# A change to a kernel

A Trainium2 kernel in raw Bass. Each change is traced through the code before it is run; then its result is given, and at the end why.

## The inputs

From the reference program:

~~~python
D_MODEL = 1024
BATCH = 1
SEQ = 256
DEPTH = 2
CHUNK = 64
Q_BLOCK = 128
HEAD_DIM = 64
D_MIX = D_MODEL
RET_HEADS = 6
RET_DIM = HEAD_DIM
DSA_HEADS = 5
DSA_DIM = HEAD_DIM
IDX_HEADS = 4
IDX_DIM = 64
DSA_TOPK_MAX = 256
DIFF_HEADS = 5
DIFF_QK_DIM = HEAD_DIM // 2
DIFF_V_DIM = 2 * DIFF_QK_DIM
D_RET = RET_HEADS * RET_DIM
D_DSA = DSA_HEADS * DSA_DIM
D_DIFF = DIFF_HEADS * DIFF_V_DIM
D_FF = 2816
N_BUCKETS = 32
MAX_DISTANCE = 128
N_BIAS_HEADS = DSA_HEADS + DIFF_HEADS
ROPE_BASE = 10000.0
LN_EPS = 1e-5
HEAD_NORM_EPS = 1e-6
DEEPNORM_ALPHA = (2 * DEPTH) ** 0.25
DEEPNORM_BETA = (8 * DEPTH) ** -0.25
IN_SPLITS = (D_RET, D_RET, D_RET, D_RET,
             D_DSA, D_DSA, D_DSA,
             IDX_HEADS * IDX_DIM, IDX_DIM, IDX_HEADS,
             2 * DIFF_HEADS * DIFF_QK_DIM, 2 * DIFF_HEADS * DIFF_QK_DIM, D_DIFF)
V_SEGMENTS = (2, 6, 12)
N_IN = sum(IN_SPLITS)
kernel_name = "hymba_style_retention_dsa_diffattn_macaron_deepnorm"
def setup_inputs(seed: int = 0) -> dict:
    key = jax.random.key(seed)
    ks = jax.random.split(key, 14)
    f32 = jnp.float32
    nrm = lambda k, shape: jax.random.normal(k, shape, f32)
    col_scale = jnp.concatenate([
        jnp.full((n,), DEEPNORM_BETA if i in V_SEGMENTS else 1.0, f32) for i, n in enumerate(IN_SPLITS)])
    return {
        "x": nrm(ks[0], (BATCH, SEQ, D_MODEL)),
        "w_in": nrm(ks[1], (DEPTH, D_MODEL, N_IN)) * (D_MODEL ** -0.5) * col_scale,
        "w_out": nrm(ks[2], (DEPTH, D_MIX, D_MODEL)) * (D_MIX ** -0.5) * DEEPNORM_BETA,
        "ffn1_wg": nrm(ks[3], (DEPTH, D_MODEL, D_FF)) * (D_MODEL ** -0.5),
        "ffn1_wu": nrm(ks[4], (DEPTH, D_MODEL, D_FF)) * (D_MODEL ** -0.5) * DEEPNORM_BETA,
        "ffn1_wd": nrm(ks[5], (DEPTH, D_FF, D_MODEL)) * (D_FF ** -0.5) * DEEPNORM_BETA,
        "ffn2_wg": nrm(ks[6], (DEPTH, D_MODEL, D_FF)) * (D_MODEL ** -0.5),
        "ffn2_wu": nrm(ks[7], (DEPTH, D_MODEL, D_FF)) * (D_MODEL ** -0.5) * DEEPNORM_BETA,
        "ffn2_wd": nrm(ks[8], (DEPTH, D_FF, D_MODEL)) * (D_FF ** -0.5) * DEEPNORM_BETA,
        "ln_g": 1.0 + 0.02 * nrm(ks[9], (DEPTH, 3, D_MODEL)),
        "ln_b": 0.02 * nrm(ks[10], (DEPTH, 3, D_MODEL)),
        "diff_lambda": 0.1 * nrm(ks[11], (DEPTH, 4, DIFF_QK_DIM)),
        "diff_subln_g": 1.0 + 0.02 * nrm(ks[12], (DEPTH, DIFF_V_DIM)),
        "rel_bias": 0.2 * nrm(ks[13], (N_BUCKETS, N_BIAS_HEADS)),
    }
def setup_inputs(seed=0):
    import zlib
    import numpy as np
    out = dict(_drawn_inputs(seed))
    spreads = {}
    factors = {'diff_subln_g': 8.0}
    for name, (base, spread) in spreads.items():
        noise = np.random.default_rng([zlib.crc32(name.encode()), seed]).standard_normal(out[name].shape)
        drawn = base * np.exp(spread * noise) if base else spread * noise
        out[name] = __import__('jax').numpy.asarray(drawn.astype(out[name].dtype))
    for name, factor in factors.items():
        out[name] = (out[name] * factor).astype(out[name].dtype)
    return out
~~~

## The kernel

This version passes the check below. Parts that the changes do not touch are left out, as marked.

~~~python
from contextlib import ExitStack
import concourse.bass as bass
from concourse import mybir
F32 = mybir.dt.float32
F32R = mybir.dt.float32r
ALU = mybir.AluOpType
ACT = mybir.ActivationFunctionType
AX_X = mybir.AxisListType.X
P = 128
SEQ = 256
TT = SEQ // P
D = 1024
KT = D // P
DFF = 2816
FT = DFF // P
DEPTH = 2
HD = 64
RET_HEADS, DSA_HEADS, IDX_HEADS, DIFF_HEADS = 6, 5, 4, 5
D_RET, D_DSA, D_DIFF = RET_HEADS * HD, DSA_HEADS * HD, DIFF_HEADS * HD
TOPK = SEQ // 4
N_BUCKETS = 32
# ... lines 22 to 25 left out
UC = 256
# ... lines 27 to 40 left out
UNITS = [
# ... lines 42 to 49 left out
NU = len(UNITS)
# ... lines 51 to 57 stand in the diff
    2: [("F", 0), ("S", 0), ("S", 1)], 3: [("S", 2), ("S", 3)],
    4: [("S", 4), ("S", 5)], 5: [("S", 6), ("S", 7)],
# ... lines 60 to 66 left out
    13: [("T", 5), ("T", 6), ("S", 18), ("S", 19)],
    14: [("V", 5), ("V", 6), ("T", 7), ("T", 8), ("S", 20), ("S", 21)],
# ... lines 69 to 75 stand in the diff
DSA0 = DIFF0 + 2 * DIFF_HEADS
RET0 = DSA0 + DSA_HEADS
NEXP = 2 * DIFF_HEADS + DSA_HEADS
SLOT_FREED = {8: 1, 10: 2, 12: 3, 14: 4, 16: 5, 18: 6, 19: 7, 20: 8, 21: 9, 22: 10}
WO_TILES = [6, 7, 4, 5, 3, 2, 1, 0]
# ... lines 81 to 92 left out
def mixer_kernel(nc, x, w_in, w_out, ffn1_wg, ffn1_wu, ffn1_wd, ffn2_wg, ffn2_wu, ffn2_wd, ln_g, ln_b,
                 diff_lambda, diff_subln_g, rel_bias, c_ident, c_onehot, c_rot, c_decay, c_lambda, out):
    wg = [ffn1_wg, ffn2_wg]
    wu = [ffn1_wu, ffn2_wu]
    wd = [ffn1_wd, ffn2_wd]
    with ExitStack() as ctx:
        def sb(name, shape, dt=F32):
            return ctx.enter_context(nc.sbuf_tensor(name, shape, dt))
        def sem(name):
            return ctx.enter_context(nc.semaphore(name))
        xT_hi = sb("xT_hi", [P, KT, SEQ], F32R)
        xT_lo = sb("xT_lo", [P, KT, SEQ], F32R)
        resid = sb("resid", [P, TT, D])
        normed = sb("normed", [P, TT, D])
        raw_gu = sb("raw_gu", [P, 4, KT * UC])
        raw_wd = sb("raw_wd", [P, 2, 2, D])
        gu_hi = sb("gu_hi", [P, 2, KT * UC], F32R)
        gu_lo = sb("gu_lo", [P, 2, KT * UC], F32R)
# ... lines 111 to 124 left out
        stats = sb("stats", [P, TT, 2, 6])
# ... lines 126 to 131 stand in the diff
        iw = sb("iw", [P, TT, IDX_HEADS])
# ... lines 133 to 136 left out
        rqkT = sb("rqkT", [P, 6, SEQ])
        rot_swap = iqT
# ... lines 139 to 141 left out
        rg = sb("rg", [P, TT, D_RET])
        nbias = sb("nbias", [P, N_BIAS, SEQ])
        decay = sb("decay", [P, RET_HEADS, SEQ])
        rot = sb("rot", [P, 2, SEQ])
# ... lines 146 to 176 left out
        mixT_hi, mixT_lo = xT_hi, xT_lo
        mixed = normed
        ps = ctx.enter_context(nc.psum_tensor("ps", [P, 8, 512], F32))
        BANK_GU, BANK_S, BANK_T, BANK_O, BANK_RET = 0, 2, 4, 6, 4
# ... lines 181 to 191 stand in the diff
        bias_in = sem("bias_in")
        out_ready = sem("out_ready")
        out_done = sem("out_done")
        gu_hi_ready = sem("gu_hi_ready")
        gu_ready = sem("gu_ready")
# ... lines 197 to 200 left out
        taken_act = sem("taken_act")
        taken_dve = sem("taken_dve")
        th_ready = sem("th_ready")
        hid_ready = sem("hid_ready")
        y_ready = sem("y_ready")
# ... lines 206 to 212 stand in the diff
        s_mm = sem("s_mm")
# ... lines 214 to 218 left out
        nbias_sel_ready = sem("nbias_sel_ready")
# ... lines 220 to 226 stand in the diff
        retp_ready = sem("retp_ready")
        v_mm = sem("v_mm")
        o_taken = sem("o_taken")
        mixed_ready = sem("mixed_ready")
# ... lines 231 to 236 stand in the diff
        diag_ready = sem("diag_ready")
# ... lines 238 to 241 left out
        class Links:
            def __init__(self, eng, s):
                self.eng, self.s, self.n, self.base = eng, s, 0, 0
            def __call__(self, ins):
                self.n += 1
                ins.then_inc(self.s, 1)
                self.eng.wait_ge(self.s, self.base + self.n)
            def later(self, ins):
                self.n += 1
                ins.then_inc(self.s, 1)
# ... lines 252 to 255 left out
        def wd_count(l, g):
            return l * WD_LAYER + g + 1 + CREDIT
        def gu_landed(l, slot, uses):
            more = ODD_LOADS - 1 if slot == ODD_SLOT else 0
            return (l * (15 + more) + uses) * 16
        ODD_SLOT = (2 + ODD) % 4
        def ffn_slot(which, pair0):
            slot = (which + pair0) % 2
            gu_before = 0 if which == 0 else 6 + NU // 4 if slot == 0 else 5 + NU // 4
# ... lines 265 to 294 left out
        def _(sp):
            def load_gu_ffn(l, which, pair0, i):
                slot, _, _ = ffn_slot(which, pair0)
                last = FFN_GU[which] + 2 * pair0 - 3
                col = pair0 * UC + i * (2 * UC)
                sp.wait_ge(gu_ready, gu_count(l, last) + i * 4)
                for half, w in enumerate((wg[which], wu[which])):
# ... lines 302 to 307 stand in the diff
                sp.wait_ge(wd_ready, wd_count(l, last) + i * 4)
                sp.dma_start(raw_wd[:, slot, :, :],
                             wd[which][l].rearrange("(a b p) c -> p a b c", b=2, p=P)[:, bass.ds(pair0 + i * 2, 1), :, :]
                             .rearrange("p a b c -> p (a b) c")).then_inc(raw_wd_in[slot], 16)
            def load_mix(l, u):
# ... lines 313 to 315 left out
                sp.wait_ge(gu_ready, gu_count(l, before))
# ... lines 317 to 327 left out
            def load_wo(l, n):
                slot, _ = wo_slot(n)
                sp.wait_ge(wd_ready, wd_count(l, WO_WD + 2 * n - 3))
# ... lines 331 to 334 left out
            def ffn_pairs(l, which):
                with sp.Fori(0, (FT // 2 - 3) // 2) as i:
                    for pair0 in (2, 3):
                        load_gu_ffn(l, which, pair0, i)
                        load_wd_ffn(l, which, pair0, i)
# ... lines 340 to 349 stand in the diff
                    load_mix(l, u)
# ... lines 351 to 360 left out
            for t in range(TT):
                sp.wait_ge(out_ready, t + 1)
                sp.dma_start(out[0, t * P:(t + 1) * P, :], resid[:, t, :]).then_inc(out_done, 16)
            sp.wait_ge(out_done, 32)
            sp.wait_ge(diag_out, 32)
        @block.tensor
        def _(pe):
            def three(out_ap, a_hi, a_lo, b_hi, b_lo, start, stop, last=None):
                pe.matmul(out_ap, a_hi, b_hi, start=start, stop=False)
                pe.matmul(out_ap, a_hi, b_lo, start=False, stop=False)
# ... lines 371 to 378 stand in the diff
                return last
            def project_first(g2, a0, a1, step, norm):
                for k in range(KT):
                    xT_wait(norm, k)
# ... lines 383 to 386 left out
            def project_N(g2, first, width, cols, bank, col0):
                for t in range(TT):
                    for k in range(KT):
                        a = k * cols + first
                        tok = slice(t * P, (t + 1) * P)
                        last = three(ps[:, bank, col0 + t * width:col0 + (t + 1) * width],
                                     xT_hi[:, k, tok], xT_lo[:, k, tok],
                                     gu_hi[:, g2, a:a + width], gu_lo[:, g2, a:a + width], k == 0, k == KT - 1)
# ... lines 395 to 405 stand in the diff
                    last = project_first(b, 0, KT * P, P, norm)
# ... lines 407 to 422 left out
            def ffn_down(l, which, f0, i):
# ... lines 424 to 426 left out
                b = f0 % 2
# ... lines 428 to 435 stand in the diff
                            last.then_inc(xT_ps, 1)
# ... lines 437 to 442 left out
            def ffn(l, which):
                norm = 3 * l + 2 * which
# ... lines 445 to 456 left out
                        down(l, g, i, False, False, hid_hi[:, b, :], hid_lo[:, b, :])
# ... lines 458 to 464 stand in the diff
                bank = BANK_S + n % 2
# ... lines 466 to 586 left out
                        wo_down(l, n)
# ... lines 588 to 594 stand in the diff
                mixer(l)
# ... lines 596 to 600 left out
        def _(act):
            def hi_gu_ffn(l, which, f0, i):
                g = FFN_GU[which] + f0
                pair0, pos = f0 // 2, f0 % 2
                slot, before, _ = ffn_slot(which, pair0)
                for half in range(2):
                    more = ODD_LOADS - 1 if which == 1 and 2 * slot + half == ODD_SLOT else 0
                    act.wait_ge(raw_gu_in[2 * slot + half],
                                gu_landed(l, 2 * slot + half, before + pair0 // 2 + 1 + more) + i * 16)
                act.wait_ge(gu_used, gu_count(l, g - 2) + i * 4)
# ... lines 611 to 616 stand in the diff
                n = KT * UNITS[u][2]
                act.wait_ge(raw_gu_in[slot], gu_landed(l, slot, uses))
                act.wait_ge(gu_used, gu_count(l, g - 2))
                act.copy(gu_hi[:, g % 2, 0:n], raw_gu[:, slot, 0:n]).then_inc(gu_hi_ready, 1)
            def hi_wd_ffn(l, which, f0, i):
# ... lines 622 to 626 left out
                act.copy(wd_hi[:, g % 2, :], raw_wd[:, slot, pos, :]).then_inc(wd_hi_ready, 1)
            def hi_wd_mix(l, n):
                g = WO_WD + n
                slot, uses = wo_slot(n // 2)
# ... lines 631 to 634 left out
            def gate_tanh(l, which, f0, i):
# ... lines 636 to 638 left out
                act.activation(th[:, f0 % 2, :], ps[:, BANK_GU + g % 2, 0:SEQ], ACT.Tanh,
                               scale=0.5).then_inc(th_ready, 1)
            def ffn(l, which, next_units):
# ... lines 642 to 648 left out
                next_units(0)
# ... lines 650 to 657 stand in the diff
                    src = ps[:, BANKS_X[k // 2], (k % 2) * SEQ:(k % 2 + 1) * SEQ]
                    if lj is None:
                        ins = act.copy(x32[:, k % 4, :], src)
                    else:
                        c = lj * KT + k
                        ins = act.activation(x32[:, k % 4, :], src, ACT.Identity, bias=shiftT[:, c:c + 1],
                                             scale=gainT[:, c:c + 1])
                    ins.then_inc(x32_ready, 1)
            def evict(l, u):
                kind, _, cols, at = UNITS[u]
                g = MIX_GU + u
                bank = BANK_GU + g % 2
                act.wait_ge(gu_used, gu_count(l, g))
                tiles = ps[:, bank, :].rearrange("p (j s) -> p j s", j=2)
                sides = ps[:, bank, 0:TT * cols].rearrange("p (t c) -> p t c", t=TT) if TT * cols <= 512 else None
                if kind == "iq":
                    act.copy(iqT[:, 0, :], tiles[:, 0, :])
                    last = act.copy(iqT[:, 1, :], ps[:, BANK_FIRST, SEQ:2 * SEQ])
                elif kind == "odd":
                    act.copy(ikT[0:HD, :], tiles[0:HD, 0, :])
                    act.copy(ikT[HD:P, :], tiles[0:HD, 0, :])
                    act.mul(iwT, tiles[:, 0, :], IDX_HEADS ** -0.5)
                    last = act.copy(tailT, tiles[:, 1, :])
                elif kind in ("aqk", "dqk"):
                    qT, kT = (aqT, akT) if kind == "aqk" else (dqT, dkT)
                    scale = -(HD ** -0.5) if kind == "aqk" else -((HD // 2) ** -0.5)
                    if at == 0:
                        last = act.mul(qT[:, 0:2, :], tiles, scale)
                    else:
                        for hk in range(2 * at, 2 * at + 2 * (cols // P)):
                            src = tiles[HD * (hk % 2):HD * (hk % 2) + HD, hk // 2 - at, :]
                            h = hk % 5
                            dst = (qT if hk < 5 else kT)[HD * (h % 2):HD * (h % 2) + HD, h // 2, :]
                            last = act.mul(dst, src, scale) if hk < 5 else act.copy(dst, src)
                elif kind == "rg":
                    act.activation(rg[:, :, at:at + cols], sides, ACT.Tanh, scale=0.5).then_inc(tanh_ready, 1)
                    return
                elif kind == "rvg":
                    act.copy(rv[:, :, cols:D_RET], sides[:, :, 0:P])
                    act.activation(rg[:, :, 0:P], sides[:, :, P:cols], ACT.Tanh, scale=0.5
# ... lines 698 to 704 stand in the diff
                last.then_inc(taken_act, 1)
            def job_of(l, job, n):
                if job == "F":
# ... lines 708 to 712 left out
                    act.copy(dv[:, :, 4 * HD:D_DIFF], turned[:, :, HD:P]).then_inc(odd_ready, 1)
                elif job == "S" and n < DIFF0:
                    act.wait_ge(s_mm, l * NMAP + n + 1)
                    act.activation(maps[:, n % 4, :], ps[:, BANK_S + n % 2, 0:MAPW], ACT.Relu,
                                   scale=HD ** -0.5).then_inc(rel_ready, 1)
                elif job == "S" and n < RET0:
                    e = n - DIFF0
                    act.wait_ge(logits_ready, l * NEXP + e + 1)
                    for t in range(TT):
                        c = slice(t * P, t * P + (t + 1) * P)
                        last = act.activation(maps[:, n % 4, c], maps[:, n % 4, c], ACT.Exp,
                                              bias=nmax[:, e, t:t + 1], scale=-1.0,
                                              accum_out=psums[:, e, t:t + 1])
                    last.then_inc(exp_ready, 1)
                elif job == "T":
                    act.wait_ge(t_mm, l * 10 + n + 1)
                    if n >= 2:
                        act.wait_ge(v_mm, l * 16 + n - 1)
# ... lines 731 to 740 stand in the diff
                        hi_wd_mix(l, 1)
                        hi_gu_ffn(l, 1, 0, 0)
                    for job, n in JOBS.get(u - 1, []):
                        job_of(l, job, n)
                act.wait_ge(gu_used, gu_count(l, MIX_GU + NU - 1))
                for n in range(KT):
                    k = WO_TILES[n]
                    act.wait_ge(mixT_mm, l * KT + n + 1)
                    act.copy(mixT_hi[:, k, :], ps[:, BANK_GU + n % 2, 0:SEQ]
                             ).then_inc(mix_hi_ready, 1)
# ... lines 751 to 754 left out
                hi_gu_ffn(l, 1, 1, 0)
            act.dma_start(ln_rows[:, 0, :], ln_g.rearrange("l j (k p) -> (l j k) p", p=P)).then_inc(params_in, 16)
# ... lines 757 to 764 stand in the diff
                    return lambda u: hi_gu_mix(l, u)
                if l < DEPTH - 1:
                    return lambda u: hi_gu_ffn(l + 1, 0, u, 0)
# ... lines 768 to 782 stand in the diff
            link = Links(dve, dve_link)
            tt = dve.tensor_tensor
# ... lines 785 to 808 stand in the diff
                dve.wait_ge(wd_hi_ready, wd_count(l, g) - CREDIT + i * 4)
                lo(wd_lo[:, g % 2, :], raw_wd[:, slot, f0 % 2, :], wd_hi[:, g % 2, :]).then_inc(wd_ready, 1)
            def lo_wd_mix(l, n):
# ... lines 812 to 815 left out
                lo(wd_lo[:, g % 2, :], raw_wd[:, slot, pos, :], wd_hi[:, g % 2, :]).then_inc(wd_ready, 1)
            def hidden(l, which, f0, i):
                g = FFN_GU[which] + f0
                bank = ps[:, BANK_GU + g % 2, :]
# ... lines 820 to 854 left out
# ... lines 855 to 861 stand in the diff
                        c = slice(half * 512, (half + 1) * 512)
# ... lines 863 to 870 stand in the diff
                            link.wait_back(1)
                            link.later(dve.bn_stats(stats[:, t, half, :], normed[:, t, c]))
# ... lines 873 to 877 left out
                    dve.bn_aggr(mean_var[:, t, :], stats[:, t, :, :].rearrange("p a b -> p (a b)")
# ... lines 879 to 885 stand in the diff
                link.later(stt(normed[:, t, :], normed[:, t, :], mean_var[:, t, 0:1], gain[:, :],
                               ALU.subtract, ALU.mult))
            def finish_out(l, j, t):
                dve.wait_ge(rstd_ready, pow_count(l, 6 + t))
                link.wait_back(0)
                stt(resid[:, t, :], normed[:, t, :], rstd[:, t:t + 1], shift[:, :], ALU.mult, ALU.add
                    ).then_inc(out_ready, 1)
# ... lines 893 to 902 stand in the diff
                    lo(xT_lo[:, k:k + 2, :], x32[:, s:s + 2, :], xT_hi[:, k:k + 2, :]).then_inc(xT_ready, 1)
            def evict(l, u):
                kind, _, cols, at = UNITS[u]
                g = MIX_GU + u
                bank = ps[:, BANK_GU + g % 2, :]
                if kind in ("rvg", "rg"):
                    first = P if kind == "rvg" else 0
                    dve.wait_ge(tanh_ready, 2 * l + (1 if kind == "rvg" else 2))
                    dst = rg[:, :, at:at + cols - first]
                    stt(dst, dst, 1.0, bank.rearrange("p (t c) -> p t c", t=TT)[:, :, first:cols],
# ... lines 913 to 930 stand in the diff
# ... lines 931 to 942 left out
                elif job == "S" and n < RET0:
# ... lines 944 to 949 left out
                    else:
# ... lines 951 to 956 stand in the diff
                            out=maps[:, n % 4, c], in0=ps[:, BANK_S + n % 2, c], in1=table[t], scale=1.0,
# ... lines 958 to 996 left out
            def diff_out(l):
                dve.wait_ge(v_mm, l * 16 + DIFF_HEADS)
                r0 = rsums[:, 0:2 * DIFF_HEADS, :].rearrange("p (h m) t -> p h m t", m=2)
                dst = mixed[:, :, D_RET + D_DSA:D]
                for t in range(TT):
                    last = tt(dst[:, t, :].rearrange("p (h d) -> p h d", d=HD),
                              ps[:, BANK_O + t, 0:D_DIFF].rearrange("p (h d) -> p h d", d=HD),
                              r0[:, :, 0, t:t + 1].broadcast_to([P, DIFF_HEADS, HD]), ALU.mult)
                link(last)
                dve.sem_inc(o_taken, 1)
                tmp = maps_tmp[:, :, 0:D_DIFF]
                link(tt(tmp, dst, dst, ALU.mult))
                dve.tensor_reduce(head_var[:, :, 0:DIFF_HEADS], heads_of(tmp, DIFF_HEADS), axis=AX_X, op=ALU.add
                                  ).then_inc(var_ready, 1)
            def diff_finish(l):
                dst = mixed[:, :, D_RET + D_DSA:D]
                dve.wait_ge(rstd_ready, pow_count(l, 2))
                link(tt(heads_of(dst, DIFF_HEADS), heads_of(dst, DIFF_HEADS),
                        spread(head_rstd[:, :, 0:DIFF_HEADS], HD), ALU.mult))
# ... lines 1016 to 1021 stand in the diff
# ... lines 1022 to 1030 left out
                link(last)
# ... lines 1032 to 1037 stand in the diff
                dst = mixed[:, :, 0:D_RET]
                link(stt(dst, dst, 0.5, rg[:, :, :], ALU.mult, ALU.mult))
            def ret_finish(l):
                dst = mixed[:, :, 0:D_RET]
                dve.wait_ge(rstd_ready, pow_count(l, 3))
                link(tt(heads_of(dst, RET_HEADS), heads_of(dst, RET_HEADS), spread(head_rstd[:, :, :], HD), ALU.mult))
                dve.sem_inc(mixed_ready, 1)
# ... lines 1045 to 1065 left out
            def mixer(l):
                for u in range(NU + 1):
                    if u >= 1:
                        evict(l, u - 1)
                    if u not in SCORES_FIRST:
# ... lines 1071 to 1121 stand in the diff
                    dve.tensor_reduce(lam_dot[:, :].rearrange("p (l m) -> p l m", m=2), lam_prod[:, :, :, :],
                                      axis=AX_X, op=ALU.add).then_inc(lam_dot_ready, 1)
# ... lines 1124 to 1130 left out
                    dve.wait_ge(bias_in, 16)
# ... lines 1132 to 1144 stand in the diff
            tt = pool.tensor_tensor
            def load_gain(n):
                l, j = divmod(n, 3)
                pool.dma_start(gain[:, :], ln_g[l, j:j + 1, :].broadcast_to([P, D])).then_inc(gain_in, 16)
                pool.dma_start(shift[:, :], ln_b[l, j:j + 1, :].broadcast_to([P, D])).then_inc(gain_in, 16)
            def root(dst, ve, src, scale, eps, n, which):
                pool.wait_ge(var_ready, which + 1)
                link(pool.tensor_scalar(ve, src, scale, eps, ALU.mult, ALU.add))
                tt(dst, ve, minus_half[:, 0:n], ALU.pow).then_inc(rstd_ready, 1)
            def norm(l, j):
                n = 3 * l + j
# ... lines 1156 to 1165 stand in the diff
                pool.wait_ge(resid_ready, n + 2)
                load_gain(n + 1)
            def head_root(l, n_heads, scale, eps, which):
                pool.wait_ge(var_ready, 8 * l + which + 1)
                link(pool.tensor_scalar(head_var[:, :, 0:n_heads], head_var[:, :, 0:n_heads], scale, eps,
                                        ALU.mult, ALU.add))
                tt(head_rstd[:, :, 0:n_heads], head_var[:, :, 0:n_heads],
                   minus_half[:, 0:TT * n_heads].rearrange("p (t h) -> p t h", t=TT), ALU.pow
                   ).then_inc(rstd_ready, 1)
            def mixer(l):
                def select(h):
                    pool.wait_ge(unsel_ready, l + 1)
                    if h >= 2:
                        pool.wait_ge(logits_ready, l * NEXP + 2 * DIFF_HEADS + h - 1)
                    tt(nbias_sel[:, h % 2, 0:P], bias_of(h)[0], unsel[:, 0:P], ALU.add)
# ... lines 1181 to 1187 stand in the diff
                select(1)
# ... lines 1189 to 1199 left out
            pool.dma_start(lam_vecs[:, :, :, :].rearrange("p l a d -> p (l a d)"),
                           diff_lambda.rearrange("(o l) a d -> o (l a d)", o=1)
                           .broadcast_to([P, DEPTH * 4 * HD // 2])).then_inc(tables_in, 16)
# ... lines 1203 to 1205 left out
# ... lines 1206 to 1212 stand in the diff
            pool.wait_ge(diag_out, 16)
# ... lines 1214 to 1226 left out
def shape_constants():
# ... lines 1228 to 1231 left out
    half, exact = N_BUCKETS // 2, N_BUCKETS // 4
# ... lines 1233 to 1236 left out
    onehot = (np.arange(N_BUCKETS)[:, None] == bucket[None, :]).astype(f)
# ... lines 1238 to 1244 stand in the diff
    dec = dec * (pos[:, None] // 64 <= pos[None, :] // 64)
# ... lines 1246 to 1264 left out
~~~

## The check

Each version is built for the chip and then run in the instruction-level simulator with its race detector on. The run must end, and the outputs must be finite and agree with the reference within bounds. A version can fail by a data race, a semaphore race, a deadlock, NaN or inf, wrong values, a read of memory that it has not written, or a refusal by the build. The simulator fills memory that was never written with NaN and refuses most reads of bytes that still belong to an earlier tile.

## Change 1, to the kernel above

~~~diff
--- before.py
+++ after.py
@@ -51,7 +51,7 @@
 ODD = 1
 ODD_LOADS = 3
 T_KINDS = ("iq", "odd", "aqk", "dqk", "rqk")
-DVE_KINDS = ("rvg", "rg", "rqk")
+DVE_KINDS = ("rvg", "rg")
 DVE_UNITS = [u for u in range(NU) if UNITS[u][0] in DVE_KINDS]
 ACT_UNITS = [u for u in range(NU) if UNITS[u][0] not in DVE_KINDS]
 JOBS = {
@@ -69,7 +69,7 @@
     15: [("V", 7), ("V", 8), ("T", 9), ("S", 22), ("V", 9), ("V", 10), ("V", 11), ("S", 23), ("S", 24),
          ("X", 0), ("V", 12), ("V", 13), ("V", 14), ("V", 15)],
 }
-SCORES_FIRST = (5, 6, 7, 8, 9, 14)
+SCORES_FIRST = (5, 6, 7, 8, 9, 12, 13, 14)
 TOPK_ROUNDS = {4: [0], 5: [1], 6: [2], 7: [3], 8: [4], 9: [5, 6], 10: [7]}
 NMAP = IDX_HEADS + DSA_HEADS + 2 * DIFF_HEADS + RET_HEADS
 DIFF0 = IDX_HEADS
@@ -126,6 +126,7 @@
         mean_var = sb("mean_var", [P, TT, 2])
         var_eps = sb("var_eps", [P, TT])
         rstd = sb("rstd", [P, TT])
+        neg_mean_rstd = sb("neg_mean_rstd", [P, TT])
         minus_half = sb("minus_half", [P, TT * RET_HEADS])
         iqT = sb("iqT", [P, 2, SEQ])
         ikT = sb("ikT", [P, SEQ])
@@ -181,11 +182,12 @@
         BANKS_Y = [2, 3, 6, 7]
         BANK_FIRST = 6
         BANKS_X = [4, 5, 2, 3]
-        x_in = sem("x_in")
+        x_in = [sem(f"x_in{t}") for t in range(TT)]
         ident_in = sem("ident_in")
         params_in = sem("params_in")
         tables_in = sem("tables_in")
         raw_gu_in = [sem(f"raw_gu_in{i}") for i in range(4)]
+        first_gu_in = [sem(f"first_gu_in{i}") for i in range(2)]
         raw_wd_in = [sem(f"raw_wd_in{i}") for i in range(2)]
         gain_in = sem("gain_in")
         diag_out = sem("diag_out")
@@ -206,7 +208,9 @@
         resid_ready = sem("resid_ready")
         var_ready = sem("var_ready")
         rstd_ready = sem("rstd_ready")
-        normed_ready = sem("normed_ready")
+        shift_ready = sem("shift_ready")
+        normed_act = sem("normed_act")
+        normed_dve = sem("normed_dve")
         xT_ps = sem("xT_ps")
         x32_ready = sem("x32_ready")
         xT_ready = sem("xT_ready")
@@ -220,7 +224,7 @@
         exp_ready = sem("exp_ready")
         comb_ready = sem("comb_ready")
         tanh_ready = sem("tanh_ready")
-        swap_ready = sem("swap_ready")
+        cos_ready = sem("cos_ready")
         rot_ready = sem("rot_ready")
         t_mm = sem("t_mm")
         pT_ready = sem("pT_ready")
@@ -231,6 +235,8 @@
         mixT_mm = sem("mixT_mm")
         mix_hi_ready = sem("mix_hi_ready")
         mix_ready = sem("mix_ready")
+        first_hi_ready = sem("first_hi_ready")
+        first_gate_ready = sem("first_gate_ready")
         ln_mm = sem("ln_mm")
         ln_taken = sem("ln_taken")
         diag_mm = sem("diag_mm")
@@ -302,6 +308,13 @@
                     sp.dma_start(raw_gu[:, 2 * slot + half, :].rearrange("p (k c) -> p k c", c=UC),
                                  w[l].rearrange("(k p) c -> p k c", p=P)[:, :, bass.ds(col, UC)],
                                  ).then_inc(raw_gu_in[2 * slot + half], 16)
+            def load_first_pair():
+                for tile in range(2):
+                    c = slice(tile * P, (tile + 1) * P)
+                    for half, w in enumerate((wg[0], wu[0])):
+                        sp.dma_start(raw_gu[:, half, :].rearrange("p (k c) -> p k c", c=UC)[:, :, c],
+                                     w[0].rearrange("(k p) c -> p k c", p=P)[:, :, c]
+                                     ).then_inc(first_gu_in[half] if tile == 0 else raw_gu_in[half], 16)
             def load_wd_ffn(l, which, pair0, i):
                 slot, _, _ = ffn_slot(which, pair0)
                 last = FFN_WD[which] + 2 * pair0 - 3
@@ -340,10 +353,13 @@
                 load_gu_ffn(l, which, FT // 2 - 1, 0)
                 load_wd_ffn(l, which, FT // 2 - 1, 0)
             sp.dma_start(ident[:, :], c_ident).then_inc(ident_in, 16)
-            sp.dma_start(resid[:, :, :], x[0].rearrange("(t p) d -> p t d", p=P)).then_inc(x_in, 16)
+            for t in range(TT):
+                sp.dma_start(resid[:, t, :], x[0, t * P:(t + 1) * P, :]).then_inc(x_in[t], 16)
+            load_first_pair()
             for l in range(DEPTH):
                 for pair in (0, 1):
-                    load_gu_ffn(l, 0, pair, 0)
+                    if (l, pair) != (0, 0):
+                        load_gu_ffn(l, 0, pair, 0)
                     load_wd_ffn(l, 0, pair, 0)
                 ffn_pairs(l, 0)
                 for u in range(NU):
@@ -371,8 +387,10 @@
                 return pe.matmul(out_ap, a_lo, b_hi, start=False, stop=stop)
             def xT_wait(n, k):
                 pe.wait_ge(xT_ready, (n * KT + k) // 2 + 1)
-            def project_T(g2, off, cols, bank, col0):
+            def project_T(g2, off, cols, bank, col0, wait_x=False):
                 for k in range(KT):
+                    if wait_x:
+                        xT_wait(0, k)
                     a = off + k * cols
                     last = three(ps[:, bank, col0:col0 + SEQ], gu_hi[:, g2, a:a + P], gu_lo[:, g2, a:a + P],
                                  xT_hi[:, k, :], xT_lo[:, k, :], k == 0, k == KT - 1)
@@ -395,11 +413,16 @@
                 return last
             def ffn_up(l, which, f0, i, norm=None):
                 g = FFN_GU[which] + f0
+                if norm == 0:
+                    pe.wait_ge(first_gate_ready, 1)
+                    project_T(0, 0, P, BANK_GU, 0, wait_x=True)
                 pe.wait_ge(gu_ready, gu_count(l, g) + i * 4)
                 s, v = psum_taken(l, g - 2)
                 pe.wait_ge(s, v + i * 4)
                 b = g % 2
-                if norm is None:
+                if norm == 0:
+                    last = project_T(b, KT * P, P, BANK_FIRST, SEQ)
+                elif norm is None:
                     project_T(b, 0, P, BANK_GU + b, 0)
                     last = project_T(b, KT * P, P, BANK_GU + b, SEQ)
                 else:
@@ -428,8 +451,8 @@
                 down(l, g, i, f0 == 0, f0 == FT - 1, hid_hi[:, b, :], hid_lo[:, b, :])
             def transposes_x(n, src, ready):
                 for t in range(TT):
-                    ready(t)
                     for k in range(KT):
+                        ready(t, k)
                         last = pe.transpose(ps[:, BANKS_X[k // 2], (k % 2) * SEQ + t * P:(k % 2) * SEQ + (t + 1) * P],
                                             src[:, t, k * P:(k + 1) * P], ident[:, :])
                         if t == TT - 1:
@@ -458,7 +481,14 @@
                 ffn_down(l, which, FT - 1, 0)
             def norm_out(l, j):
                 n = 3 * l + j
-                transposes_x(n + 1, normed, lambda t: pe.wait_ge(normed_ready, 2 * n + t + 1))
+                def ready(t, k):
+                    if k == 0 and t == 0:
+                        pe.wait_ge(normed_act, 2 * n + 1)
+                    if k == 0 and t == 1:
+                        pe.wait_ge(normed_dve, n + 1)
+                    if k == KT // 2 and t == 1:
+                        pe.wait_ge(normed_act, 2 * n + 2)
+                transposes_x(n + 1, normed, ready)
             def map_blocks():
                 return [(0, 0, 0), (P, 1, 0), (2 * P, 1, 1)]
             def scores(l, n):
@@ -588,7 +618,7 @@
             pe.sem_inc(gu_used, CREDIT)
             pe.sem_inc(wd_used, CREDIT)
             pe.wait_ge(ident_in, 16)
-            transposes_x(0, resid, lambda t: pe.wait_ge(x_in, 16))
+            transposes_x(0, resid, lambda t, k: pe.wait_ge(x_in[t], 16))
             for l in range(DEPTH):
                 ffn(l, 0)
                 norm_out(l, 0)
@@ -611,6 +641,11 @@
                 act.copy(gu_hi[:, g % 2, :].rearrange("p (h k c) -> p h k c", h=2, c=P),
                          raw_gu[:, 2 * slot:2 * slot + 2, :].rearrange("p h (k c) -> p h k c", c=UC)
                          [:, :, :, pos * P:(pos + 1) * P]).then_inc(gu_hi_ready, 1)
+            def hi_first(half):
+                act.wait_ge(first_gu_in[half], 16)
+                ins = act.copy(gu_hi[:, 0, half * KT * P:(half + 1) * KT * P].rearrange("p (k c) -> p k c", c=P),
+                               raw_gu[:, half, :].rearrange("p (k c) -> p k c", c=UC)[:, :, 0:P])
+                ins.then_inc(first_hi_ready if half == 0 else gu_hi_ready, 1)
             def hi_gu_mix(l, u):
                 g = MIX_GU + u
                 slot, uses = mix_slot(u)
@@ -650,8 +685,15 @@
                 hi_wd_ffn(l, which, FT - 1, 0)
                 gate_tanh(l, which, FT - 1, 0)
                 next_units(1)
-            def x_out(n, lj):
-                for k in range(KT):
+            def normalise(n, t, c):
+                act.wait_ge(shift_ready, 2 * n + t + 1)
+                act.activation(normed[:, t, c], normed[:, t, c], ACT.Identity, bias=neg_mean_rstd[:, t:t + 1],
+                               scale=rstd[:, t:t + 1]).then_inc(normed_act, 1)
+            def norm(n):
+                normalise(n, 0, slice(0, D))
+                normalise(n, 1, slice(512, D))
+            def x_out(n, lj, tiles=range(KT)):
+                for k in tiles:
                     act.wait_ge(xT_ps, n * KT + (k | 1) + 1)
                     if n * KT + k >= 4:
                         act.wait_ge(xT_ready, (n * KT + k - 4) // 2 + 1)
@@ -698,7 +740,13 @@
                                    ).then_inc(tanh_ready, 1)
                     return
                 elif kind == "rqk":
-                    return
+                    r = at // 2
+                    act.wait_ge(cos_ready, 3 * l + r + 1)
+                    if l > 0 or r > 0:
+                        act.wait_ge(rot_ready, 3 * l + r)
+                    for q in range(4):
+                        a, b = 32 * q, 32 * (q ^ 1)
+                        last = act.copy(rot_swap[b:b + 32, :, :], tiles[a:a + 32])
                 else:
                     dst = {"av": av, "dv": dv, "rv": rv}[kind]
                     last = act.copy(dst[:, :, at:at + cols], sides)
@@ -731,10 +779,13 @@
                     act.copy(mapsT[:, n % 2, :], ps[:, BANK_T + n % 2, 0:MAPW]).then_inc(pT_ready, 1)
             def mixer(l):
                 for u in range(NU + 1):
-                    if u >= 1:
+                    rotated = u >= 1 and UNITS[u - 1][0] == "rqk"
+                    if u >= 1 and not rotated:
                         evict(l, u - 1)
                     if 1 <= u < NU - 1:
                         hi_gu_mix(l, u + 1)
+                    if rotated:
+                        evict(l, u - 1)
                     if u == NU - 2:
                         hi_wd_mix(l, 0)
                     if u == NU - 1:
@@ -757,8 +808,10 @@
             act.dma_start(ln_rows[:, 1, :], ln_b.rearrange("l j (k p) -> (l j k) p", p=P)).then_inc(params_in, 16)
             act.dma_start(rel_rows, rel_bias).then_inc(params_in, 16)
             act.dma_start(onehot, c_onehot).then_inc(params_in, 16)
-            x_out(0, None)
-            hi_gu_ffn(0, 0, 0, 0)
+            x_out(0, None, range(0, 4))
+            hi_first(0)
+            x_out(0, None, range(4, KT))
+            hi_first(1)
             hi_gu_ffn(0, 0, 1, 0)
             def next_after_ffn(l, which):
                 if which == 0:
@@ -768,15 +821,18 @@
                 return lambda u: None
             for l in range(DEPTH):
                 ffn(l, 0, next_after_ffn(l, 0))
+                norm(3 * l)
                 x_out(3 * l + 1, 3 * l)
                 if l == 0:
                     act.wait_ge(lam_dot_ready, 1)
                     act.activation(lam_exp[:, :, :].rearrange("p l m -> p (l m)"), lam_dot[:, :],
                                    ACT.Exp).then_inc(lam_exp_ready, 1)
                 mixer(l)
+                norm(3 * l + 1)
                 x_out(3 * l + 2, 3 * l + 1)
                 ffn(l, 1, next_after_ffn(l, 1))
                 if l < DEPTH - 1:
+                    norm(3 * l + 2)
                     x_out(3 * l + 3, 3 * l + 2)
         @block.vector
         def _(dve):
@@ -785,24 +841,35 @@
             stt = dve.scalar_tensor_tensor
             def lo(dst, raw, hi):
                 return tt(dst, raw, hi.bitcast(F32), ALU.subtract)
-            def lo_gu_ffn(l, which, f0, i):
+            def lo_first(half):
+                dve.wait_ge(*((first_hi_ready, 1) if half == 0 else (gu_hi_ready, 1)))
+                c = slice(half * KT * P, (half + 1) * KT * P)
+                lo(gu_lo[:, 0, c].rearrange("p (k c) -> p k c", c=P),
+                   raw_gu[:, half, :].rearrange("p (k c) -> p k c", c=UC)[:, :, 0:P],
+                   gu_hi[:, 0, c].rearrange("p (k c) -> p k c", c=P)
+                   ).then_inc(first_gate_ready if half == 0 else gu_ready, 1)
+            def lo_gu_ffn(l, which, f0, i, halves=(0, 1)):
                 g = FFN_GU[which] + f0
                 pair0, pos = f0 // 2, f0 % 2
                 slot, _, _ = ffn_slot(which, pair0)
                 dve.wait_ge(gu_hi_ready, gu_count(l, g) - CREDIT + i * 4)
-                for half in range(2):
+                for half in halves:
                     c = slice(half * KT * P, (half + 1) * KT * P)
                     last = lo(gu_lo[:, g % 2, c].rearrange("p (k c) -> p k c", c=P),
                               raw_gu[:, 2 * slot + half, :].rearrange("p (k c) -> p k c", c=UC)
                               [:, :, pos * P:(pos + 1) * P],
                               gu_hi[:, g % 2, c].rearrange("p (k c) -> p k c", c=P))
-                last.then_inc(gu_ready, 1)
-            def lo_gu_mix(l, u):
+                if 1 in halves:
+                    last.then_inc(gu_ready, 1)
+            def lo_gu_mix(l, u, halves=(0, 1)):
                 g = MIX_GU + u
                 slot, _ = mix_slot(u)
                 n = KT * UNITS[u][2]
                 dve.wait_ge(gu_hi_ready, gu_count(l, g) - CREDIT)
-                lo(gu_lo[:, g % 2, 0:n], raw_gu[:, slot, 0:n], gu_hi[:, g % 2, 0:n]).then_inc(gu_ready, 1)
+                c = slice(halves[0] * n // 2, (halves[-1] + 1) * n // 2)
+                last = lo(gu_lo[:, g % 2, c], raw_gu[:, slot, c], gu_hi[:, g % 2, c])
+                if 1 in halves:
+                    last.then_inc(gu_ready, 1)
             def lo_wd_ffn(l, which, f0, i):
                 g = FFN_WD[which] + f0
                 slot, _, _ = ffn_slot(which, f0 // 2)
@@ -855,7 +922,6 @@
             def norm_sums(l, j):
                 n = 3 * l + j
                 last = n == 3 * DEPTH - 1
-                finish = finish_out if last else finish_norm
                 dve.wait_ge(resid_ready, n + 1)
                 for t in range(TT):
                     for half in range(2):
@@ -863,8 +929,8 @@
                         dve.wait_ge(y_ready, 4 * n + 2 * t + half + 1)
                         link.later(stt(normed[:, t, c], resid[:, t, c], ALPHA, ps[:, BANKS_Y[2 * t + half], :],
                                        ALU.mult, ALU.add))
-                    if t == 1:
-                        finish(l, j, 0)
+                    if t == 1 and last:
+                        finish_out(l, j, 0)
                     for half in range(2):
                         c = slice(half * 512, (half + 1) * 512)
                         if t == 0:
@@ -879,7 +945,10 @@
                                 ).then_inc(var_ready, 1)
                     if last:
                         out_gain(t)
-                finish(l, j, 1)
+                if last:
+                    finish_out(l, j, 1)
+                else:
+                    finish_norm(l, j, 1)
             def out_gain(t):
                 dve.wait_ge(gain_in, 32 * 3 * DEPTH)
                 dve.wait_ge(var_ready, 8 * DEPTH - 2 + t + 1)
@@ -893,10 +962,11 @@
             def finish_norm(l, j, t):
                 n = 3 * l + j
                 dve.wait_ge(rstd_ready, pow_count(l, {0: 0, 1: 4, 2: 6}[j] + t))
-                dve.tensor_scalar(normed[:, t, :], normed[:, t, :], mean_var[:, t, 0:1], rstd[:, t:t + 1],
-                                  ALU.subtract, ALU.mult).then_inc(normed_ready, 1)
-            def x_split(n):
-                for k in range(0, KT, 2):
+                c = slice(0, 512)
+                dve.tensor_scalar(normed[:, t, c], normed[:, t, c], mean_var[:, t, 0:1], rstd[:, t:t + 1],
+                                  ALU.subtract, ALU.mult).then_inc(normed_dve, 1)
+            def x_split(n, tiles=range(0, KT, 2)):
+                for k in tiles:
                     s = k % 4
                     dve.wait_ge(x32_ready, n * KT + k + 2)
                     link(dve.tensor_copy(xT_hi[:, k:k + 2, :], x32[:, s:s + 2, :]))
@@ -913,18 +983,8 @@
                         ALU.add, ALU.mult).then_inc(taken_dve, 1)
                 elif kind == "rqk":
                     dve.wait_ge(gu_used, gu_count(l, g))
-                    r = at // 2
-                    if l > 0 or r > 0:
-                        dve.wait_ge(rot_ready, 3 * l + r)
-                    tiles = bank.rearrange("p (j s) -> p j s", j=2)
-                    tt(rqkT[:, at:at + 2, :], tiles, rot[:, 0:1, :].broadcast_to([P, 2, SEQ]), ALU.mult)
-                    for q in range(4):
-                        a, b = 32 * q, 32 * (q ^ 1)
-                        last = tt(rot_swap[b:b + 32, :, :], tiles[a:a + 32],
-                                  rot[a:a + 32, 1:2, :].broadcast_to([32, 2, SEQ]), ALU.mult)
-                    last.then_inc(swap_ready, 1)
-                    dve.wait_ge(swap_ready, 3 * l + r + 1)
-                    dve.sem_inc(taken_dve, 1)
+                    tt(rqkT[:, at:at + 2, :], bank.rearrange("p (j s) -> p j s", j=2),
+                       rot[:, 0:1, :].broadcast_to([P, 2, SEQ]), ALU.mult).then_inc(cos_ready, 1)
             def job_of(l, job, n):
                 if job == "S" and n < DIFF0:
                     dve.wait_ge(rel_ready, l * IDX_HEADS + n + 1)
@@ -951,6 +1011,8 @@
                         table = bias_of(DSA_HEADS + e // 2)
                     if n in SLOT_FREED:
                         dve.wait_ge(t_mm, l * 10 + SLOT_FREED[n])
+                    if n == DSA0 + 2:
+                        dve.wait_ge(var_ready, 8 * l + 3)
                     for t in range(TT):
                         c = slice(t * P, t * P + (t + 1) * P)
                         last = dve.tensor_tensor_reduce(
@@ -1016,6 +1078,11 @@
                 link(tt(heads_of(dst, DIFF_HEADS), heads_of(dst, DIFF_HEADS),
                         subln[:, l, :].unsqueeze(1).unsqueeze(1).broadcast_to([P, TT, DIFF_HEADS, HD]), ALU.mult))
                 dve.sem_inc(mixed_ready, 1)
+            def mix_split(l, n):
+                k = WO_TILES[n]
+                dve.wait_ge(mix_hi_ready, l * KT + n + 1)
+                tt(mixT_lo[:, k, :], ps[:, BANK_GU + n % 2, 0:SEQ],
+                   mixT_hi[:, k, :].bitcast(F32), ALU.subtract).then_inc(mix_ready, 1)
             def ret_centre(l):
                 dve.wait_ge(v_mm, l * 16 + 16)
                 dst = mixed[:, :, 0:D_RET]
@@ -1032,6 +1099,7 @@
                 dve.sem_inc(o_taken, 1)
                 link(tt(head_tmp[:, :, :], dst, dst, ALU.mult))
                 lo_wd_mix(l, 2)
+                mix_split(l, 2)
                 dve.tensor_reduce(head_var[:, :, :], heads_of(head_tmp[:, :, :], RET_HEADS), axis=AX_X, op=ALU.add
                                   ).then_inc(var_ready, 1)
             def ret_gate(l):
@@ -1071,51 +1139,48 @@
                         next_weights(l, u)
                     for job, n in JOBS.get(u - 1, []):
                         job_of(l, job, n)
-                        if (job, n) == ("S", DSA0 + 1):
-                            diff_out(l)
-                        if (job, n) == ("S", DSA0 + 3):
-                            diff_finish(l)
                         if (job, n) == ("V", 9):
                             dsa_out(l)
                     if u in SCORES_FIRST:
                         next_weights(l, u)
+                    if ("V", DIFF_HEADS - 1) in JOBS.get(u - 1, []):
+                        diff_out(l)
+                    if ("V", DIFF_HEADS - 1) in JOBS.get(u - 2, []):
+                        diff_finish(l)
                     for h in range(DIFF_HEADS):
                         if ("T", h) in JOBS.get(u, []):
                             combine(l, h)
                     for r in TOPK_ROUNDS.get(u, []):
                         topk_round(l, r)
                 dve.wait_ge(gu_used, gu_count(l, MIX_GU + NU - 1))
-                def mix_split(n):
-                    k = WO_TILES[n]
-                    dve.wait_ge(mix_hi_ready, l * KT + n + 1)
-                    tt(mixT_lo[:, k, :], ps[:, BANK_GU + n % 2, 0:SEQ],
-                       mixT_hi[:, k, :].bitcast(F32), ALU.subtract).then_inc(mix_ready, 1)
-                mix_split(0)
-                mix_split(1)
+                mix_split(l, 0)
+                mix_split(l, 1)
                 ret_centre(l)
-                mix_split(2)
-                mix_split(3)
+                mix_split(l, 3)
                 ret_gate(l)
                 lo_wd_mix(l, 3)
                 ret_finish(l)
-                mix_split(4)
+                mix_split(l, 4)
                 lo_wd_mix(l, 4)
                 for n in range(5, KT):
-                    mix_split(n)
+                    mix_split(l, n)
                     lo_wd_mix(l, n)
             def pow_count(l, n):
                 return 8 * l + n + 1
             dve.sem_inc(gu_ready, CREDIT)
             dve.sem_inc(wd_ready, CREDIT)
             dve.sem_inc(taken_dve, CREDIT)
-            x_split(0)
-            lo_gu_ffn(0, 0, 0, 0)
+            x_split(0, [0])
+            lo_first(0)
+            x_split(0, [2, 4, 6])
+            lo_first(1)
             lo_gu_ffn(0, 0, 1, 0)
             for l in range(DEPTH):
                 ffn(l, 0, lambda: lo_gu_mix(l, 0))
                 norm_sums(l, 0)
-                lo_gu_mix(l, 1)
+                lo_gu_mix(l, 1, halves=[0])
                 x_split(3 * l + 1)
+                lo_gu_mix(l, 1, halves=[1])
                 if l == 0:
                     dve.wait_ge(tables_in, 16 * 5)
                     link(tt(lam_prod[:, :, :, :], lam_vecs[:, :, 0:4:2, :], lam_vecs[:, :, 1:4:2, :], ALU.mult))
@@ -1132,13 +1197,15 @@
                     link(dve.memset(nbias[0:HD, DSA_HEADS:N_BIAS, SEQ - HD:SEQ], UNSEEN))
                 mixer(l)
                 norm_sums(l, 1)
-                lo_gu_ffn(l, 1, 1, 0)
+                lo_gu_ffn(l, 1, 1, 0, halves=[0])
                 x_split(3 * l + 2)
+                lo_gu_ffn(l, 1, 1, 0, halves=[1])
                 ffn(l, 1, (lambda: lo_gu_ffn(l + 1, 0, 0, 0)) if l < DEPTH - 1 else None)
                 norm_sums(l, 2)
                 if l < DEPTH - 1:
-                    lo_gu_ffn(l + 1, 0, 1, 0)
+                    lo_gu_ffn(l + 1, 0, 1, 0, halves=[0])
                     x_split(3 * l + 3)
+                    lo_gu_ffn(l + 1, 0, 1, 0, halves=[1])
         @block.gpsimd
         def _(pool):
             link = Links(pool, pool_link)
@@ -1156,10 +1223,15 @@
                 for t in range(TT):
                     root(rstd[:, t:t + 1], var_eps[:, t:t + 1], mean_var[:, t, 1:2], 1.0, LN_EPS, 1,
                          8 * l + {0: 0, 1: 4, 2: 6}[j] + t)
+                    if n < 3 * DEPTH - 1:
+                        pool.wait_ge(rstd_ready, 8 * l + {0: 0, 1: 4, 2: 6}[j] + t + 1)
+                        pool.tensor_scalar(neg_mean_rstd[:, t:t + 1], mean_var[:, t, 0:1], rstd[:, t:t + 1], -1.0,
+                                           ALU.mult, ALU.mult).then_inc(shift_ready, 1)
                 if n == 3 * DEPTH - 1:
                     return
                 pool.wait_ge(gain_in, 32 * (n + 1))
-                pool.wait_ge(normed_ready, 2 * n + 2)
+                pool.wait_ge(normed_dve, n + 1)
+                pool.wait_ge(normed_act, 2 * n + 2)
                 link(tt(resid[:, :, :], normed[:, :, :], gain[:, :].unsqueeze(1).broadcast_to([P, TT, D]), ALU.mult))
                 tt(resid[:, :, :], resid[:, :, :], shift[:, :].unsqueeze(1).broadcast_to([P, TT, D]), ALU.add
                    ).then_inc(resid_ready, 1)
@@ -1181,7 +1253,9 @@
                     tt(nbias_sel[:, h % 2, P:MAPW], bias_of(h)[1], unsel[:, P:MAPW], ALU.add
                        ).then_inc(nbias_sel_ready, 1)
                 def rotate(r):
-                    pool.wait_ge(swap_ready, 3 * l + r + 1)
+                    unit = [u for u in range(NU) if UNITS[u][0] == "rqk"][r]
+                    pool.wait_ge(taken_act, l * len(ACT_UNITS) + ACT_UNITS.index(unit) + 1)
+                    link(tt(rot_swap[:, :, :], rot_swap[:, :, :], rot[:, 1:2, :].broadcast_to([P, 2, SEQ]), ALU.mult))
                     tt(rqkT[:, 2 * r:2 * r + 2, :], rqkT[:, 2 * r:2 * r + 2, :], rot_swap[:, :, :], ALU.add
                        ).then_inc(rot_ready, 1)
                 select(0)
@@ -1206,7 +1280,8 @@
             pool.dma_start(rot[:, :, :], c_rot).then_inc(tables_in, 16)
             pool.dma_start(decay[:, :, :], c_decay).then_inc(tables_in, 16)
             link(pool.memset(minus_half[:, :], -0.5))
-            pool.wait_ge(x_in, 16)
+            for t in range(TT):
+                pool.wait_ge(x_in[t], 16)
             pool.sem_inc(resid_ready, 1)
             pool.wait_ge(ln_taken, 1)
             pool.dma_start(diag_dram.rearrange("(h c) -> h c", c=MAPW), diag).then_inc(diag_out, 16)
@@ -1238,7 +1313,7 @@
     inv = f(10000.0) ** (-np.arange(0, HD, 2, dtype=f) / f(HD))
     ang = np.arange(SEQ).astype(f)[None, :] * inv[:, None]
     cos, sin = np.cos(ang), np.sin(ang)
-    rot = np.stack([np.concatenate([cos] * 4), np.concatenate([sin, -sin] * 2)], axis=1).astype(f)
+    rot = np.stack([np.concatenate([cos] * 4), np.concatenate([-sin, sin] * 2)], axis=1).astype(f)
     gamma = 1.0 - 2.0 ** (-5.0 - np.arange(RET_HEADS))
     pos = np.arange(SEQ)
     dec = gamma[:, None, None] ** np.abs(pos[:, None] - pos[None, :]) * HD ** -0.5
~~~

### Trace

1. Hunks in order.
- `DVE_KINDS` loses "rqk"; `SCORES_FIRST` gains 12 and 13.
- New `neg_mean_rstd` [P,2]. `x_in` becomes two semaphores; new `first_gu_in`, `shift_ready`, `normed_act`, `normed_dve`, `cos_ready`, `first_hi_ready`, `first_gate_ready`.
- SP: `load_first_pair` splits raw_gu 0 and 1 by column tile; x is loaded per t.
- PE: the first `ffn_up` does gate, then up; `ready(t, k)`.
- ACT: `hi_first`, `normalise`, `x_out` tiles, rqk copies into `rot_swap`, rqk evict after `hi_gu_mix`.
- DVE: `lo_first`, half-wise `lo_gu_*`, half-row `finish_norm`, rqk cosine product only, a `var_ready` wait at S 16, moved `diff_out`/`diff_finish`, `mix_split(l, 2)` inside `ret_centre`.
- Pool: `neg_mean_rstd`, new waits, sine product in `rotate`. Host: the sign of `rot`.

2. First pair counts. Tile 0 increments `first_gu_in[half]` to 16, tile 1 `raw_gu_in[half]` to 16. `hi_gu_ffn(0, 0, 1, 0)` reads columns 128:256 and waits one load, 16, which is tile 1's. `hi_first(0)` waits only tile 0 and reads 0:128. Later totals are unchanged, because one increment of 16 still reaches each `raw_gu_in`. Each semaphore has one DMA in flight here, as the Trainium skill's DMA page asks ("DMA: Bandwidth & Descriptors").

3. Can the start lock? ACT: x_out 0..3, hi_first(0), x_out 4..7, hi_first(1). x_out k=4 waits `xT_ready` 1 and k=6 waits 2. DVE: split 0 gives 1; `lo_first(0)` waits `first_hi_ready`, which precedes k=4 on ACT; split 2 gives 2. `hi_first(1)` makes `gu_hi_ready` 1, which `lo_first(1)` awaits. No cycle appears.

4. PE's first gate: `project_T(0, 0, P, BANK_GU, 0, wait_x=True)` into bank 0, columns 0:256, after `first_gate_ready`. Up goes to bank 6, columns 256:512, after `gu_ready`. g = 0, so b = 0. All xT waits happened in the gate loop. `project_first`'s bank lines are left out, but the "iq" evict reads `tiles[:, 0, :]` and `ps[:, BANK_FIRST, SEQ:2 * SEQ]`, the same two places. The two groups lie in different banks, so neither clears the other's written-bits.

5. Normalisation, n = 0. Pool root increments `rstd_ready`, pool waits for it, and `tensor_scalar(mean, rstd, -1)` yields -mean·rstd; `shift_ready` becomes 1, then 2. ACT computes rstd·x − mean·rstd for t=0 whole and t=1 columns 512:1024; DVE does t=1 columns 0:512. Row and column coverage is complete and disjoint.
- Could ACT overwrite `normed` t=0 under `bn_stats`? `shift_ready` follows `var_ready`, incremented by `bn_aggr`, which consumes those statistics; its link waits are left out.
- Pool reads resid inputs after `normed_dve` n+1 and `normed_act` 2n+2. A rewrite of `neg_mean_rstd` is therefore behind ACT's reads. For n = 5 both ACT and pool skip this path.

6. Transposes: t=0 waits `normed_act` 2n+1; t=1, k=0 waits `normed_dve`; k=4 waits `normed_act` 2n+2. k=4 starts at column 512, matching the split. PE may now write banks 2 and 3 while DVE still reads t=1's sums? Those sums sit in `BANKS_Y[2]`, `[3]`, banks 6 and 7; t=0's banks 2 and 3 were read before its statistics.

7. Half-wise `lo`: for units of n elements the slices are 0:n/2 and n/2:n; `gu_ready` is incremented only with half 1. `x_split` between them waits `x32_ready`, which needs no unit-1 weights.

8. Rotation sign. Old: dst[b] = tile[a]·rot[a], with rot[a] = sin for q = 0, b = 32. New: pool multiplies dst[b] by rot[b]; the second group is now `sin`. Equal, and for q = 1 both are -sin.

9. rqk hazards. DVE reads the bank, increments `cos_ready`; ACT waits 3l+r+1 and then reads the same bank, so no two engines meet in it. ACT's four copies end in `taken_act`, which PE's reuse and `rotate` both await. The rotate value is l·len(ACT_UNITS)+index+1; `taken_act` receives no credit and the rg/rvg evicts return early. `rot_swap` reuse is guarded by `rot_ready` 3l+r. Is `iqT` free at r = 0? ACT itself waits `s_mm` for maps 0..3 in jobs 2 and 3; the rqk units' places in `UNITS` are left out. Pool reads `rot` after DVE's `tables_in` 80, through `cos_ready` and `taken_act`.

10. ACT's late evict: `hi_gu_mix(l, u + 1)` waits `gu_used` of unit u-1, already finished by PE. PE's next use of that bank waits for the later `taken_act`; no loop forms.

11. `var_ready` wait at map 16: 8l+3 comes from `diff_out`, on DVE itself. If V 4 stood in the same JOBS entry as S 16 or later, DVE would wait on itself. Lines for entries 6 to 12 are left out. Entry 13 holds S 18 and 19, no V; so V 4 is in at most 12. Top-k ends at u = 10, after that turn's jobs, so S 14 is in entry 10 or later if it needs the selection. That leaves S 16 in 11 or 12. Nothing printed puts V 4 at or after S 16.

12. `diff_finish` follows one turn later and waits `rstd_ready` 8l+3. Pool's call order is left out. The old place was after S 17; mixed_ready still gets diff before dsa, whose call follows V 9 in entry 15. `o_taken` precedes V 5 of entry 14.

13. `mix_split(l, 2)` in `ret_centre` stands after `sem_inc(o_taken)`. n = 2 is tile 4, columns 512:640, outside ret columns 0:384. Its bank needs `mix_split(l, 0)`, already issued. `lo_wd_mix(l, 2)` comes before it as in the old order.

14. Weighing. All printed counts agree, and new operands are legal: pool touches no PSUM, and partition starts are multiples of 32. The riskiest new access is the rqk bank shared by DVE and ACT, closed by `act.wait_ge(cos_ready, 3 * l + r + 1)`. The remaining risk is a deadlock around the S 16 wait or the pool order, in lines left out. A pass is forecast.

Verdict before the run: it passes the check (chance of passing: 74 in 100).

### Result

The version passed the check.

## Why change 1 passed

A near version failed with a semaphore race:

~~~text
SemaphoreRace: PE (I-420) waits for semaphore $100 x_in >= 16, which can be met by SP (I-53) (incremented it to 16) and also by SP (I-54) (incremented it to 32): on hardware the wait may pass after either.
~~~

From that version to this one (the hunks that bear on the fault; one other is left out):

~~~diff
--- before.py
+++ after.py
@@ -183,9 +183,10 @@
         BANK_FIRST = 6
         BANKS_X = [4, 5, 2, 3]
-        x_in = sem("x_in")
+        x_in = [sem(f"x_in{t}") for t in range(TT)]
         ident_in = sem("ident_in")
         params_in = sem("params_in")
         tables_in = sem("tables_in")
         raw_gu_in = [sem(f"raw_gu_in{i}") for i in range(4)]
+        first_gu_in = [sem(f"first_gu_in{i}") for i in range(2)]
         raw_wd_in = [sem(f"raw_wd_in{i}") for i in range(2)]
         gain_in = sem("gain_in")
@@ -263,6 +264,5 @@
         def gu_landed(l, slot, uses):
             more = ODD_LOADS - 1 if slot == ODD_SLOT else 0
-            first = 1 if slot < 2 else 0
-            return (l * (15 + more) + uses + first) * 16
+            return (l * (15 + more) + uses) * 16
         ODD_SLOT = (2 + ODD) % 4
         def ffn_slot(which, pair0):
@@ -314,5 +314,6 @@
                     for half, w in enumerate((wg[0], wu[0])):
                         sp.dma_start(raw_gu[:, half, :].rearrange("p (k c) -> p k c", c=UC)[:, :, c],
-                                     w[0].rearrange("(k p) c -> p k c", p=P)[:, :, c]).then_inc(raw_gu_in[half], 16)
+                                     w[0].rearrange("(k p) c -> p k c", p=P)[:, :, c]
+                                     ).then_inc(first_gu_in[half] if tile == 0 else raw_gu_in[half], 16)
             def load_wd_ffn(l, which, pair0, i):
                 slot, _, _ = ffn_slot(which, pair0)
@@ -354,5 +355,5 @@
             sp.dma_start(ident[:, :], c_ident).then_inc(ident_in, 16)
             for t in range(TT):
-                sp.dma_start(resid[:, t, :], x[0, t * P:(t + 1) * P, :]).then_inc(x_in, 16)
+                sp.dma_start(resid[:, t, :], x[0, t * P:(t + 1) * P, :]).then_inc(x_in[t], 16)
             load_first_pair()
             for l in range(DEPTH):
@@ -618,5 +619,5 @@
             pe.sem_inc(wd_used, CREDIT)
             pe.wait_ge(ident_in, 16)
-            transposes_x(0, resid, lambda t, k: pe.wait_ge(x_in, 16 * (t + 1)))
+            transposes_x(0, resid, lambda t, k: pe.wait_ge(x_in[t], 16))
             for l in range(DEPTH):
                 ffn(l, 0)
@@ -642,5 +643,5 @@
                          [:, :, :, pos * P:(pos + 1) * P]).then_inc(gu_hi_ready, 1)
             def hi_first(half):
-                act.wait_ge(raw_gu_in[half], 16)
+                act.wait_ge(first_gu_in[half], 16)
                 ins = act.copy(gu_hi[:, 0, half * KT * P:(half + 1) * KT * P].rearrange("p (k c) -> p k c", c=P),
                                raw_gu[:, half, :].rearrange("p (k c) -> p k c", c=UC)[:, :, 0:P])
@@ -1278,5 +1281,6 @@
             pool.dma_start(decay[:, :, :], c_decay).then_inc(tables_in, 16)
             link(pool.memset(minus_half[:, :], -0.5))
-            pool.wait_ge(x_in, 16)
+            for t in range(TT):
+                pool.wait_ge(x_in[t], 16)
             pool.sem_inc(resid_ready, 1)
             pool.wait_ge(ln_taken, 1)
~~~

The easiest place to break was the split load of `x`. Two `sp.dma_start` calls now fill `resid[:, 0, :]` and `resid[:, 1, :]`, and PE starts transposing as soon as the first has landed. In the near version both incremented one `x_in`, and PE waited `16 * (t + 1)`. The message names that wait: `x_in >= 16` can be met by SP I-53 or SP I-54.

The Trainium skill's page "DMA: Bandwidth & Descriptors" gives the chip's reason. A DMA's engines finish independently, so early increments of the second load can fill the count while part of the first is missing. That rule decides the case, and it asks for one semaphore per in-flight slot.

Here `x_in = [sem(f"x_in{t}") for t in range(TT)]`, `.then_inc(x_in[t], 16)` and `pe.wait_ge(x_in[t], 16)` leave one DMA per count, so 16 means that half is whole. Pool waits for both.

The first weight pair had the same shape: two column tiles on one `raw_gu_in[half]`, with `hi_first` waiting 16. Now tile 0 alone reaches `first_gu_in[half]`, and the extra `first` term in `gu_landed` is gone. The message names only `x_in`; whether the shared `raw_gu_in` alone would have failed is not shown.

The trace in hindsight. The forecast was right. Step 2 came nearest to the deciding point: it gave `first_gu_in` and `raw_gu_in` one DMA in flight each. `x_in`, which the message names, appears only in step 1's list and is never tested; step 14 ranked the rqk bank as riskiest instead. Step 11's "That leaves S 16 in 11 or 12" is a guess: the printed entries do not exclude entry 10, and the place of V 4 is left out. Step 9's freedom of `iqT`, step 12's Pool order and step 5's link waits also rested on left-out lines. The pass settles the deadlock doubts of steps 11 and 12 for the simulated build.

To carry over. When one DMA is split so that a consumer can start on the first part, check that each part in flight has its own semaphore: on a shared count, 16 does not show that the first part has landed.
